# A change to a kernel

A Trainium2 kernel in raw Bass. Each change is traced through the code before it is run; then its result is given, and at the end why.

## The inputs

From the reference program:

~~~python
D_MODEL = 1024
BATCH = 1
SEQ = 256
DEPTH = 4
N_MIXERS = 3
N_A = (DEPTH + 2) // 3
N_B = (DEPTH + 1) // 3
N_C = DEPTH // 3
N_HEADS = 16
HEAD_DIM = D_MODEL // N_HEADS
D_FF = ((8 * D_MODEL // 3 + 127) // 128) * 128
ROPE_THETA = 500000.0
ROT_DIM = HEAD_DIM // 4
Q_BLOCK = 128
EPS = 1e-6
NEG = -1e30
MOBA_BLOCK = 256
MOBA_TOPK = 3
MOBA_Q_CHUNK = 32
MLA_Q_RANK = 384
MLA_KV_RANK = 256
MLA_NOPE = 64
MLA_ROPE = 32
MLA_V = 64
MLA_IN = MLA_Q_RANK + MLA_KV_RANK + MLA_ROPE
DEPTH_2 = 2
HEAD_DIM_2 = 64
DA_HEADS = 4
DA_QK = HEAD_DIM_2
DA_V = 2 * HEAD_DIM_2
DA_WIDTH = DA_HEADS * DA_V
ROT_DIM_2 = HEAD_DIM_2 // 4
SC_WIDTH = 256
SC_GROUPS = 4
CONV_W = 3
GLA_HEADS = 4
GLA_DK = 32
GLA_DV = 64
GLA_KW = GLA_HEADS * GLA_DK
GLA_VW = GLA_HEADS * GLA_DV
GLA_GATE_RANK = 16
GLA_GATE_TEMP = 16.0
GLA_CHUNK = 64
MIX_WIDTH = DA_WIDTH + SC_WIDTH + GLA_VW
IN_WIDTH = 3088
PEER_HEADS = 8
PEER_NKEYS = 128
PEER_EXPERTS = PEER_NKEYS * PEER_NKEYS
PEER_HALF = 128
PEER_TOPK = 16
def setup_inputs(seed=0):
    out = dict(first_inputs(seed))
    for name, value in second_inputs(seed + 1).items():
        if name != "x":
            out[name + "_2"] = value
    return out
def setup_inputs(seed=0):
    import zlib
    import numpy as np
    out = dict(_drawn_inputs(seed))
    spreads = {}
    factors = {'mla_q_norm': 8.0,
     'mla_kv_norm': 5.017,
     'diff_norm_2': 4.348,
     'gla_b_gate_2': 2.971,
     'gla_norm_2': 6.99,
     'norm_ffn_2': 7.541}
    for name, (base, spread) in spreads.items():
        noise = np.random.default_rng([zlib.crc32(name.encode()), seed]).standard_normal(out[name].shape)
        drawn = base * np.exp(spread * noise) if base else spread * noise
        out[name] = __import__('jax').numpy.asarray(drawn.astype(out[name].dtype))
    for name, factor in factors.items():
        out[name] = (out[name] * factor).astype(out[name].dtype)
    return out
~~~

## The kernel

This version passes the check below. Parts that the changes do not touch are left out, as marked.

~~~python
import math
from contextlib import ExitStack
import numpy as np
import concourse.bass as bass
from concourse import mybir
F32 = mybir.dt.float32
U32 = mybir.dt.uint32
I32 = mybir.dt.int32
F32R = mybir.dt.float32r
ALU = mybir.AluOpType
ACT = mybir.ActivationFunctionType
AX = mybir.AxisListType.X
P = 128
# ... lines 14 to 17 left out
HEADS = 16
# ... lines 19 to 44 left out
SPLIT = ("ffn", "sb", "moba", "peer")
NORMS = ("norm", "norm_split", "norm_final")
MIXERS = ("sb", "moba", "mla", "mix2")
# ... lines 48 to 58 left out
    used, mixed, after = 0, 0, {}
# ... lines 60 to 79 left out
    def __init__(self, kind, i=None, j=None, which=None, gain=None, last=None):
        self.kind, self.i, self.j, self.which, self.gain, self.last = kind, i, j, which, gain, last
# ... lines 82 to 96 left out
RAISES = {
    "norm": dict(square_sum=2, mean_square=2, rstd=2, normed=4, turned=4, moved_even=2,
                 moved_odd=2, gains=1),
    "norm_split": dict(square_sum=2, mean_square=2, rstd=2, normed=4, turned=4, moved_even=2,
                     moved_odd=2, gains=1, x_hi=4),
    "norm_final": dict(square_sum=2, mean_square=2, rstd=2, normed=4, gains=1),
# ... lines 103 to 108 left out
    "moba": dict(wide_hi=12, wide_lo=12, wide=12, wide_read=12, deep=4, half_deep=1, resid=4, rotated=1, turned=8, moved_even=4,
                 moved_odd=4, scores=HEADS, masked=HEADS, row_max=HEADS, exps=HEADS,
                 probs=HEADS, probs_T=HEADS, weights=HEADS, mixed=HEADS, mixed_read=HEADS),
    "mla": dict(wide=18, wide_read=18, deep=4, half_deep=1, resid=4, rotated=3, mean_square=1, rstd=1,
                turned=20, moved_even=10, moved_odd=10,
                scores=HEADS, masked=HEADS, row_max=HEADS, exps=HEADS,
                probs=HEADS, probs_T=HEADS, weights=HEADS, mixed=HEADS, mixed_read=HEADS),
    "mix2": dict(wide=14, wide_read=14, deep=4, half_deep=1, resid=4, rotated=2, mean_square=2, rstd=2,
                 turned=10, moved_even=5, moved_odd=5,
                 scores=8, masked=8, row_max=8, exps=8, probs=8, probs_T=4, weights=4,
                 mixed=4, mixed_read=4),
    "peer": dict(wide_hi=8, wide_lo=8, wide=8, wide_read=8, resid=4),
}
def plan():
    phases = []
    for i in range(DEPTH):
        phases += [Phase("norm_split", gain=("norm_ffn1", i)), Phase("ffn", which=1, i=i),
# ... lines 126 to 128 left out
    phases.append(Phase("norm_final", gain=("final_norm", None), last=False))
    for i in range(DEPTH2):
        phases += [Phase("norm", gain=("norm_mix_2", i)), Phase("mix2", i=i),
                   Phase("norm_split", gain=("norm_ffn_2", i)), Phase("peer", i=i)]
    phases.append(Phase("norm_final", gain=("norm_final_2", None), last=True))
    total = {}
    for n, ph in enumerate(phases):
        ph.n = n
        ph.at = dict(total)
        for name, count in RAISES[ph.kind].items():
            total[name] = total.get(name, 0) + count
    return phases
def build(nc, A, out, stop=None):
    phases = plan()[:stop]
    ctx = ExitStack()
    with ctx:
# ... lines 145 to 156 left out
        with ExitStack() as ffn_stage:
            def split(name, shape):
                return [ffn_stage.enter_context(nc.sbuf_tensor(f"{name}_{part}", shape, F32R))
# ... lines 160 to 220 left out
        ident = sb("ident", [P, P])
# ... lines 222 to 264 left out
        bank = [pair[i // 2][:, (i % 2) * 512:(i % 2 + 1) * 512] for i in range(8)]
        acc = [[bank[0], bank[1]], [bank[2], bank[3]]]
        work = bank[4:8]
        S = {name: sem(name) for name in (
# ... lines 269 to 272 left out
            "turned",
            "moved_even",
            "moved_odd",
# ... lines 276 to 348 left out
        def split_at(ph, j):
            return 1 - j if ph.n > 1 and phases[ph.n - 2].kind in MIXERS else j
        def splits_in_mixer(ph):
            after = phases[ph.n + 2:ph.n + 3]
# ... lines 353 to 364 left out
        def panels(ph):
# ... lines 366 to 375 left out
            if ph.kind == "mix2":
                return of("mix2", A["w_in_2"][ph.i], KT, xT)
            if ph.kind == "peer":
                return of("pq", A["peer_w_q_2"][ph.i], KT, xT)
            return []
        def out_weights(ph):
            return {"sb": lambda: A["sb_w_o"][ph.j], "moba": lambda: A["moba_w_o"][ph.j],
                    "mla": lambda: A["mla_w_o"][ph.j], "mix2": lambda: A["w_out_2"][ph.i]}[ph.kind]()
# ... lines 384 to 394 left out
        def turned_to(ph, g):
# ... lines 396 to 405 left out
            if ph.kind == "mix2":
# ... lines 407 to 413 left out
        def move_turned(eng, ph, groups, op, name):
            for g in groups:
                n = ph.at.get("turned", 0) + g
                if n % 2 != (0 if name == "moved_even" else 1):
                    continue
                parts, dst, cols = turned_to(ph, g)
                eng.wait_ge(S["turned"], seen(n + 1))
                src = work[n % 4][0:parts, 0:cols]
# ... lines 422 to 425 left out
        for ph in phases:
# ... lines 427 to 432 left out
        def splits_early(ph):
            after = phases[ph.n + 2:ph.n + 3]
# ... lines 435 to 438 left out
        def _(sp):
# ... lines 440 to 454 left out
            def panel(ph, k):
                w, kt, _, c0, n, _ = panels(ph)[k]
                load_wide(ph, k, lambda slot: [(wide_ring[:, slot, 0:kt, 0:n],
                                                w.rearrange("(k p) n -> p k n", p=P)[:, :, c0:c0 + n])])
            for ph in phases:
# ... lines 460 to 482 left out
                elif ph.kind in ("sb", "moba", "mla", "mix2", "peer"):
                    if ph.kind == "mix2" and ph.i > 0:
                        sp.wait_ge(S["row_used"], ROWS_USED * ph.i)
                        sp.wait_ge(S["row_mixed"], ROWS_MIXED * ph.i)
                    for k in range(len(panels(ph))):
                        if not (ph.kind == "peer" and k == 0):
                            panel(ph, k)
                    if ph.kind != "peer":
                        for k in range(4):
                            if ph.kind == "mix2" and k == 2 and ph.n + 2 < len(phases):
                                panel(phases[ph.n + 2], 0)
                            load_deep(ph, k, out_weights(ph))
            last = phases[-1]
            if last.kind == "norm_final":
# ... lines 497 to 504 left out
        def _(pe):
            mm = nc.tensor.matmul
            def await_wide(ph, k):
                g = ph.at.get("wide", 0) // 2 + k
                need = 16 * wide_dmas[g]
                pe.wait_ge(wide_in[g % GSLOTS], need)
            def await_deep(ph, k):
                d = ph.at.get("deep", 0) + k
                need = 16 * (d // DSLOTS + 1)
                pe.wait_ge(deep_in[d % DSLOTS], need)
            def split_mm(o, w, x, start, stop):
                mm(o, w[0], x[0], start=start, stop=False, skip_group_check=True)
                mm(o, w[0], x[1], start=False, stop=False, skip_group_check=True)
                return mm(o, w[1], x[0], start=False, stop=stop, skip_group_check=True)
            def split_products(ph):
                for k, (_, _, _, _, _, layout) in enumerate(panels(ph)):
                    for j in range(2):
                        pe.wait_ge(S["wide_lo"], ph.at["wide_lo"] + 2 * k + j + 1)
                        t = ph.at["wide"] + 2 * k + j
                        pe.wait_ge(S["wide_read"], t - 3)
                        for i in range(2):
                            for c in range(KT):
                                if layout == "T":
                                    left = [w[:, split_at(ph, j), c, i] for w in (wide_hi, wide_lo)]
                                    right = [x[:, c] for x in (x_hi, x_lo)]
                                else:
                                    left = [x[:, c, i * P:(i + 1) * P] for x in (x_hi, x_lo)]
                                    right = [w[:, split_at(ph, j), c].rearrange("p u m -> p (u m)")
                                             for w in (wide_hi, wide_lo)]
                                ins = split_mm(work[t % 4][:, i * TOK:(i + 1) * TOK], left, right,
                                               c == 0, c == KT - 1)
                        ins.then_inc(S["wide"], 1)
            def wide_products(ph):
                for k in range(len(panels(ph))):
                    if ph.kind == "mla" and k == 2:
                        pe.wait_ge(S["rotated"], ph.at["rotated"] + 1)
                        turn_groups(ph, 0, ml_c_groups)
                        pe.wait_ge(S["moved_even"], ph.at["moved_even"] + 2)
                        pe.wait_ge(S["moved_odd"], ph.at["moved_odd"] + 2)
                    for j in range(2):
                        wide_product(ph, k, j)
            def wide_product(ph, k, j):
                _, kt, src, c0, n, layout = panels(ph)[k]
                if j == 0:
                    await_wide(ph, k)
                t = ph.at["wide"] + 2 * k + j
                pe.wait_ge(S["wide_read"], seen(t - 3))
                b, w = work[t % 4], wide_ring[:, (ph.at["wide"] // 2 + k) % GSLOTS]
                if layout == "rows":
                    for c in range(kt):
                        ins = mm(b[:, 0:n], src[:, c, j * P:(j + 1) * P], w[:, c, 0:n],
                                 start=c == 0, stop=c == kt - 1)
                elif layout == "T":
                    for i in range(2):
                        m = (2 * j + i) * P
                        for c in range(kt):
                            ins = mm(b[:, i * TOK:(i + 1) * TOK], w[:, c, m:m + P], src[:, c, :],
                                     start=c == 0, stop=c == kt - 1)
                else:
                    for c in range(kt):
                        ins = mm(b[0:n, 0:P], w[:, c, 0:n], src[:, c, j * P:(j + 1) * P],
                                 start=c == 0, stop=c == kt - 1)
                ins.then_inc(S["wide"], 1)
            def deep_product(ph, k, last, lhs):
                await_deep(ph, k)
                w = deep_ring[:, (ph.at.get("deep", 0) + k) % DSLOTS]
                for t in range(TT):
                    for c in range(2):
                        for h in range(2):
                            ins = mm(acc[t][h][:, :], lhs(c)[:, t * P:(t + 1) * P],
                                     w[:, c, h * 512:(h + 1) * 512],
                                     start=k == 0 and c == 0,
                                     stop=last and c == 1, skip_group_check=True)
                    if last and t == 0:
                        ins.then_inc(S["half_deep"], 1)
                ins.then_inc(S["deep"], 1)
            def turn_groups(ph, first, groups):
                for g, tiles in enumerate(groups):
                    n = ph.at["turned"] + first + g
                    pe.wait_ge(S["moved_even" if n % 2 == 0 else "moved_odd"], seen((n - 4) // 2 + 1))
                    for i, src in enumerate(tiles):
# ... lines 586 to 592 stand in the diff
                        g = ph.at.get("turned", 0) + 2 * t + half
                        pe.wait_ge(S["moved_even" if g % 2 == 0 else "moved_odd"], seen((g - 4) // 2 + 1))
                        for i in range(4):
                            c = 4 * half + i
# ... lines 597 to 602 stand in the diff
                at = ph.at
                def gate_up(s, r=None):
                    for j in range(2):
                        n = at.get("wide_lo", 0) + 2 * s + j + 1
                        pe.wait_ge(S["wide_lo"], n if r is None else r * 8 + n)
                        t = at.get("wide", 0) + 2 * s + j
                        if r is None:
                            pe.wait_ge(S["wide_read"], seen(t - 3))
                        else:
                            pe.wait_ge(S["wide_read"], r * 8 + (t - 3))
                        for u in range(2):
                            for k in range(KT):
                                ins = split_mm(work[t % 4][:, u * TOK:(u + 1) * TOK],
                                               [w[:, split_at(ph, j), k, u] for w in (wide_hi, wide_lo)],
                                               [x[:, k] for x in (x_hi, x_lo)],
                                               k == 0, k == KT - 1)
                        ins.then_inc(S["wide"], 1)
                def down(s, r=None):
                    need = at.get("wide", 0) + 2 * (s + 1)
                    pe.wait_ge(S["wide_read"], need if r is None else r * 8 + need)
                    need = at.get("deep_lo", 0) + s + 1
                    pe.wait_ge(S["deep_lo"], need if r is None else r * 4 + need)
                    t0 = at.get("wide", 0) + 2 * s
                    panel = ((last_deep_hi, last_deep_lo) if s == FFN_STEPS - 1 else
                             (deep_hi, deep_lo))
                    for t in range(TT):
                        for c in range(2):
                            for h in range(2):
                                ins = split_mm(acc[t][h][:, :],
                                               [x[:, (t0 + c) % 4, t * P:(t + 1) * P]
                                                for x in (hid_hi, hid_lo)],
                                               [w[:, c, h * 512:(h + 1) * 512]
                                                for w in panel],
                                               s == 0 and c == 0 and r is None,
                                               s == FFN_STEPS - 1 and c == 1)
                        if s == FFN_STEPS - 1 and t == 0:
                            ins.then_inc(S["half_deep"], 1)
                    ins.then_inc(S["deep"], 1)
                for s in range(3):
                    gate_up(s)
                    if s:
                        down(s - 1)
                with pe.Fori(0, 2) as r:
                    for s in range(3, 7):
                        gate_up(s, r)
                        down(s - 1, r)
                down(FFN_STEPS - 1)
            def out_product(ph, k, src):
                deep_product(ph, k, k == 3, lambda c: src[:, 2 * k + c, :])
            def stick_breaking(ph):
                split_products(ph)
                pe.wait_ge(S["wide_read"], ph.at["wide_read"] + 12)
                at = ph.at
                def scores(h):
                    pe.wait_ge(S["masked"], seen(at.get("masked", 0) + h))
                    q, k = ([x[p0:p0 + HD, h // 2] for p0 in (0, HD)] for x in (sb_qT, sb_kT))
                    for j in range(2):
                        mm(work[j][:, 0:TOK], k[j][:, 0:P], q[j], start=True, stop=True)
                    for j in range(2):
                        mm(work[j][:, TOK:TRI], k[j][:, P:TOK], q[j][:, P:TOK], start=True,
                           stop=True).then_inc(S["scores"], 1)
                def tails(h):
                    pe.wait_ge(S["softplus"], at.get("softplus", 0) + h + 1)
                    pe.wait_ge(S["tail_read"], at.get("tail_read", 0) + h)
                    sp_ = sb_sp[:, h % 3]
                    mm(work[2][:, 0:P], later[:], sp_[:, 0:P], start=True, stop=True)
                    mm(work[2][:, P:TOK], later[:], sp_[:, P:TOK], start=True, stop=False,
                       skip_group_check=True)
                    mm(work[2][:, P:TOK], ones[:], sp_[:, TOK:TRI], start=False, stop=True,
                       skip_group_check=True)
                    mm(work[2][:, TOK:TRI], later[:], sp_[:, TOK:TRI], start=True, stop=True,
                       skip_group_check=True).then_inc(S["tail"], 1)
                for i in range(HEADS + 4):
                    if i < HEADS and i % 2 == 0:
                        scores(i)
                    if 0 <= i - 2 < HEADS:
                        tails(i - 2)
                    if 0 <= i - 3 < HEADS:
                        mix_values(ph, i - 3, sb_v, sb_w)
                    if i >= 7 and (i - 7) % 4 == 0:
                        pe.wait_ge(S["mixed_read"], seen(at.get("mixed_read", 0) + i - 3))
                        out_product(ph, (i - 7) // 4, oT)
            def mix_values(ph, h, v, w):
                pe.wait_ge(S["weights"], ph.at.get("weights", 0) + h + 1)
                pe.wait_ge(S["mixed_read"], ph.at.get("mixed_read", 0) + h)
                o, w, c = work[3][:, (h % 2) * TOK:(h % 2 + 1) * TOK], w[:, h % 2], (h // 2) * P
                mm(o[:, 0:P], v[:, 0, c:c + P], w[:, 0:P], start=True, stop=True, skip_group_check=True)
                mm(o[:, P:TOK], v[:, 0, c:c + P], w[:, P:TOK], start=True, stop=False,
                   skip_group_check=True)
                mm(o[:, P:TOK], v[:, 1, c:c + P], w[:, TOK:TRI], start=False, stop=True,
                   skip_group_check=True).then_inc(S["mixed"], 1)
            def soft_scores(ph, u, q, k):
                pe.wait_ge(S["masked"], seen(ph.at.get("masked", 0) + u - 1))
                mm(work[u % 2][:, 0:P], q[:, 0:P], k[:, 0:P], start=True, stop=True)
                mm(work[u % 2][:, P:TRI], q[:, P:TOK], k, start=True, stop=True).then_inc(S["scores"], 1)
            def soft_scores_of_two(ph, u, qk):
                pe.wait_ge(S["masked"], seen(ph.at.get("masked", 0) + u))
                (q0, k0), (q1, k1) = qk(u), qk(u + 1)
                mm(work[0][:, 0:P], q0[:, 0:P], k0[:, 0:P], start=True, stop=True)
                mm(work[1][:, 0:P], q1[:, 0:P], k1[:, 0:P], start=True, stop=True)
                mm(work[0][:, P:TRI], q0[:, P:TOK], k0, start=True, stop=True).then_inc(S["scores"], 1)
                mm(work[1][:, P:TRI], q1[:, P:TOK], k1, start=True, stop=True).then_inc(S["scores"], 1)
            def turn_probs(ph, u, n, b):
                pe.wait_ge(S["probs"], ph.at.get("probs", 0) + u + 1)
                pe.wait_ge(S["weights"], ph.at.get("weights", 0) + n)
                for i in range(3):
                    ins = nc.tensor.transpose(work[2][:, i * P:(i + 1) * P],
                                              b[:, u % b.shape[1], i * P:(i + 1) * P], ident[:])
# ... lines 711 to 724 left out
            def block_attention(ph):
# ... lines 726 to 729 left out
                pe.wait_ge(S["moved_even"], ph.at["moved_even"] + 4)
                pe.wait_ge(S["moved_odd"], ph.at["moved_odd"] + 4)
# ... lines 732 to 735 left out
            def latent_attention(ph):
# ... lines 737 to 740 left out
                pe.wait_ge(S["moved_even"], ph.at["moved_even"] + 10)
                pe.wait_ge(S["moved_odd"], ph.at["moved_odd"] + 10)
# ... lines 743 to 745 left out
            def parallel_mixer(ph):
# ... lines 747 to 751 left out
                def earlier_pairs(n):
# ... lines 753 to 756 left out
                    ins = mm(bank[2 + n // NSUB][:, at_n:at_n + 64], m2_ks[:, slot, 0:P], q,
                             start=True, stop=True, skip_group_check=True)
                    if n > NSUB:
                        ins = mm(bank[0][:, at_n:at_n + 64], m2_ks[:, slot, P:TOK], q,
                                 start=True, stop=True, skip_group_check=True)
# ... lines 762 to 766 left out
                mm(bank[0][:, 0:TOK], gate2[:, i], m2_lr[0:GLA_RANK], start=True,
# ... lines 768 to 771 left out
                for t in range(TT):
                    pe.wait_ge(S["diag_ready"], 2 * i + t + 1)
                    for ii in range(SUB):
                        ins = mm(bank[1][:, (t * SUB + ii) * 4:(t * SUB + ii) * 4 + 4],
                                 m2_diag[:, t, ii].rearrange("p n j -> p (n j)"), head_of[:],
                                 start=True, stop=True, skip_group_check=True)
# ... lines 778 to 787 left out
                for t in range(TT):
                    for h in range(GLA_HEADS):
                        o = bank[1][:, t * 256 + h * 64:t * 256 + h * 64 + 64]
                        for kt in range(t + 1):
                            ins = mm(o, m2_AT[:, 0 if t == 0 else 1 + kt, h],
                                     m2_gv[:, kt, h * 64:h * 64 + 64], start=kt == 0, stop=kt == t,
                                     skip_group_check=True)
                ins.then_inc(S["gla_mm"], 1)
                pe.wait_ge(S["moved_even"], at["moved_even"] + 2)
                pe.wait_ge(S["moved_odd"], at["moved_odd"] + 2)
                for u in range(2 * DA_HEADS + 4):
# ... lines 799 to 804 left out
                    if u >= 4 and u % 2 == 0 and u // 2 - 2 < DA_HEADS:
# ... lines 806 to 808 left out
                        o, w = work[3][:, (h % 2) * 256:(h % 2) * 256 + 256], core_c[:, h % 2]
                        v = m2_v[:, :, h * DA_V:(h + 1) * DA_V]
                        mm(o[:, 0:P], w[:, 0:P], v[:, 0], start=True, stop=True, skip_group_check=True)
                        mm(o[:, P:256], w[:, P:TOK], v[:, 0], start=True, stop=False,
                           skip_group_check=True)
                        mm(o[:, P:256], w[:, TOK:TRI], v[:, 1], start=False, stop=True,
                           skip_group_check=True).then_inc(S["mixed"], 1)
# ... lines 816 to 819 left out
                pe.wait_ge(S["moved_even"], at["moved_even"] + 4)
                pe.wait_ge(S["moved_odd"], at["moved_odd"] + 4)
# ... lines 822 to 824 left out
            def product_keys(ph):
                at, i = ph.at, ph.i
                mixer = phases[ph.n - 2].at
                pe.wait_ge(S["moved_even"], mixer["moved_even"] + 5)
                pe.wait_ge(S["moved_odd"], mixer["moved_odd"] + 5)
                def queries(h):
# ... lines 831 to 833 left out
                    for m in range(2):
                        for c in range(KT):
                            ins = split_mm(work[j][:, m * TOK:(m + 1) * TOK],
# ... lines 837 to 839 left out
                def key_scores(h):
# ... lines 841 to 843 left out
                    for t in range(TT):
                        for m in range(2):
                            o = work[2 + j][:, (2 * t + m) * P:(2 * t + m + 1) * P]
                            ins = mm(o, pk_q[:, j, m, t * P:(t + 1) * P], pk_keysT[:, m], start=True,
                                     stop=True, skip_group_check=True)
# ... lines 849 to 857 left out
                for s in range(STEPS):
# ... lines 859 to 861 left out
                    for k, n in enumerate(on_tensor(s)):
# ... lines 863 to 868 left out
                        for h in range(2):
                            ins = mm(acc[t][h][:, :], pk_diag[:, s % 2, k],
                                     row_at(ph, row)[:, h * 512:(h + 1) * 512], start=first, stop=last,
                                     skip_group_check=True)
                        ins.then_inc(S["row_mixed"], 1)
            pe.wait_ge(S["identity"], 1)
            for ph in phases:
                {"norm": norm, "norm_split": norm, "norm_final": lambda ph: None, "ffn": ffn, "sb": stick_breaking,
                 "moba": block_attention, "mla": latent_attention, "mix2": parallel_mixer,
                 "peer": product_keys}[ph.kind](ph)
        @block.scalar
        def _(act):
# ... lines 881 to 903 left out
            def norm(ph):
# ... lines 905 to 910 left out
                if ph.kind == "norm":
                    move_turned(act, ph, range(4), move, "moved_even")
                elif ph.kind == "norm_split":
                    before = phases[max(ph.n - 1, 0)]
                    early = splits_early(before) or splits_in_mixer(before)
                    if not early and ph.n + 1 < len(phases):
                        wide_half(phases[ph.n + 1], 0, 0)
                    for g in range(4):
                        n = ph.at.get("turned", 0) + g
                        act.wait_ge(S["turned"], n + 1)
                        t, half = g // 2, g % 2
                        A_(x_hi[:, 4 * half:4 * half + 4, t * P:(t + 1) * P],
                           work[n % 4][:, :].rearrange("p (a b) -> p a b", a=4),
                           ACT.Copy).then_inc(S["x_hi"], 1)
                    if ph.n + 1 < len(phases):
                        wide_half(phases[ph.n + 1], 0, 1)
# ... lines 927 to 947 left out
            def ffn(ph):
                at = ph.at
                def silu(s, j, r=None):
# ... lines 951 to 957 left out
                    A_(silu_buf[:, n % 2], work[n % 4][:, 0:TOK], ACT.Silu).then_inc(S["silu"], 1)
# ... lines 959 to 987 left out
                if splits_early(ph):
                    wide_half(phases[ph.n + 2], 0, 0)
# ... lines 990 to 1007 left out
            def first_half(ph):
                if splits_in_mixer(ph):
                    act.wait_ge(S["mixed"], ph.at.get("mixed", 0) + RAISES[ph.kind]["mixed"])
                    wide_half(phases[ph.n + 2], 0, 0)
# ... lines 1012 to 1019 left out
            def move_probs(ph, h):
                act.wait_ge(S["probs_T"], ph.at.get("probs_T", 0) + h + 1)
                act.wait_ge(S["mixed"], seen(ph.at.get("mixed", 0) + h - 1))
                A_(core_c[:, h % 2], work[2][:, 0:TRI], ACT.Copy).then_inc(S["weights"], 1)
# ... lines 1024 to 1031 left out
            def block_attention(ph):
                projections(ph)
                move_turned(act, ph, range(8), move, "moved_even")
                softmax_heads(ph)
            def latent_attention(ph):
                move_turned(act, ph, range(20), move, "moved_even")
                softmax_heads(ph)
            def take(ph, turn):
# ... lines 1040 to 1042 left out
                b, n = work[t % 4], 512
# ... lines 1044 to 1059 left out
            def parallel_mixer(ph):
# ... lines 1061 to 1093 left out
                move_turned(act, ph, range(4), move, "moved_even")
# ... lines 1095 to 1100 left out
                move_turned(act, ph, range(4, 10), move, "moved_even")
                first_half(ph)
            def product_keys(ph):
# ... lines 1104 to 1114 left out
                def copy_q(h):
                    act.wait_ge(S["wide"], at["wide"] + h + 1)
                    act.wait_ge(S["key_scores"], PK_HEADS * i + max(h - 1, 0))
                    A_(pk_q[:, h % 2].rearrange("p m t -> p (m t)"), work[h % 2][:, :],
                       ACT.Copy).then_inc(S["wide_read"], 1)
                def copy_scores(h):
                    act.wait_ge(S["key_scores"], PK_HEADS * i + h + 1)
                    A_(pk_S[:, h].rearrange("p t m n -> p (t m n)"), work[2 + h % 2][:, :],
# ... lines 1123 to 1136 left out
                for s in range(STEPS):
# ... lines 1138 to 1147 left out
                    for k, n in enumerate(on_tensor(s)):
                        A_(pk_diag[:, s % 2, k], ident[:], ACT.Copy,
                           scale=pk_coef[:, s % 2, n:n + 1]).then_inc(S["diag_made"], 1)
            for ph in phases:
                {"norm": norm, "norm_split": norm, "norm_final": norm, "ffn": ffn, "sb": stick_breaking,
                 "moba": block_attention, "mla": latent_attention, "mix2": parallel_mixer,
                 "peer": product_keys}[ph.kind](ph)
        @block.vector
        def _(dve):
# ... lines 1157 to 1167 left out
            def split_projections(ph):
                wide_half(ph, 0, 1)
                n_panels = len(panels(ph))
                for k in range(n_panels):
                    for j in range(2):
                        t = ph.at["wide"] + 2 * k + j
                        dve.wait_ge(S["wide"], t + 1)
                        b, c = work[t % 4][:, :], 4 * k + 2 * j
# ... lines 1176 to 1185 left out
            def latent_projections(ph):
                for k, (_, _, _, c0, n, layout) in enumerate(panels(ph)):
                    if ph.kind == "mla" and k == 2:
                        latent_norms(ph)
                    for j in range(2):
                        t = ph.at["wide"] + 2 * k + j
                        dve.wait_ge(S["wide"], t + 1)
                        b = work[t % 4]
# ... lines 1194 to 1252 left out
            def norm(ph):
                at = ph.at
                gslot = at.get("gains", 0) % 2
                to_resid = ph.kind == "norm_final" and not ph.last
                dve.wait_ge(gain_in[gslot], 16 * (at.get("gains", 0) // 2 + 1))
                for t in range(TT):
                    if t == 1 or ph.n == 0 or phases[ph.n - 1].kind not in ADDS:
# ... lines 1260 to 1267 left out
                if ph.kind == "norm":
                    move_turned(dve, ph, range(4), move, "moved_odd")
                elif ph.kind == "norm_split":
                    before = phases[max(ph.n - 1, 0)]
                    early = splits_early(before) or splits_in_mixer(before)
                    if not early and ph.n + 1 < len(phases):
                        wide_half(phases[ph.n + 1], 0, 0)
                    for g in range(4):
                        n = at.get("turned", 0) + g
# ... lines 1277 to 1279 left out
                        V.tensor_tensor(lo, work[n % 4][:, :].rearrange("p (a b) -> p a b", a=4),
                                        hi.bitcast(F32), ALU.subtract
                                        ).then_inc(S["moved_odd" if n % 2 else "moved_even"], 1)
# ... lines 1283 to 1286 left out
            def add_deep(ph, n, scale):
                for t in range(TT):
                    if t == 1 and ph.n + 1 < len(phases) and phases[ph.n + 1].kind in NORMS:
                        mean_square(phases[ph.n + 1], 0)
# ... lines 1291 to 1294 left out
                    for h in range(2):
                        r = resid[:, t, h * 512:(h + 1) * 512]
                        V.scalar_tensor_tensor(out=r, in0=acc[t][h][:, :], scalar=scale, in1=r,
                                               op0=ALU.mult, op1=ALU.add).then_inc(S["resid"], 1)
            def ffn(ph):
                at = ph.at
                def gated(s, j, r=None):
# ... lines 1302 to 1309 left out
                    V.tensor_tensor(hidden[:, n % 2], work[n % 4][:, TOK:2 * TOK], silu_buf[:, n % 2],
# ... lines 1311 to 1346 left out
                if splits_early(ph):
                    wide_half(phases[ph.n + 2], 0, 0)
                add_deep(ph, FFN_STEPS, 0.5)
            def mixed_out(ph, h, o):
                dve.wait_ge(S["mixed"], ph.at.get("mixed", 0) + h + 1)
                p0 = HD * (h % 2)
                V.tensor_copy(o[p0:p0 + HD, h // 2], work[3][p0:p0 + HD, (h % 2) * TOK:(h % 2 + 1) * TOK]
                              ).then_inc(S["mixed_read"], 1)
            def stick_breaking(ph):
                at = ph.at
                split_projections(ph)
                for i in range(HEADS + 3):
                    if i < HEADS:
                        dve.wait_ge(S["scores"], at.get("scores", 0) + i + 1)
                        dve.wait_ge(S["tail_read"], seen(at.get("tail_read", 0) + i - 2))
                        V.scalar_tensor_tensor(out=sb_z[:, i % 3], in0=work[i % 2][:, 0:TRI],
# ... lines 1363 to 1371 left out
                    if 0 <= i - 2 < HEADS:
# ... lines 1373 to 1375 left out
                        V.tensor_tensor(sb_arg[:, h % 2], sb_z[:, h % 3], work[2][:, 0:TRI],
# ... lines 1377 to 1379 left out
                if splits_in_mixer(ph):
                    wide_half(phases[ph.n + 2], 0, 0)
                add_deep(ph, 4, 1.0)
            def soft_mask(ph, u, scale):
                dve.wait_ge(S["scores"], ph.at.get("scores", 0) + u + 1)
                dve.wait_ge(S["exps"], seen(ph.at.get("exps", 0) + u - 1))
                V.scalar_tensor_tensor(out=core_a[:, u % 2], in0=work[u % 2][:, 0:TRI], scalar=scale,
# ... lines 1387 to 1401 left out
            def softmax_heads(ph, scale, o):
# ... lines 1403 to 1409 left out
                if splits_in_mixer(ph):
                    wide_half(phases[ph.n + 2], 0, 0)
# ... lines 1412 to 1425 left out
            def block_attention(ph):
# ... lines 1427 to 1434 left out
                move_turned(dve, ph, range(8), move, "moved_odd")
# ... lines 1436 to 1439 left out
            def latent_norms(ph):
# ... lines 1441 to 1459 left out
                move_turned(dve, ph, range(4), move, "moved_odd")
            def latent_attention(ph):
# ... lines 1462 to 1473 left out
                move_turned(dve, ph, range(4, 20), move, "moved_odd")
                softmax_heads(ph, MLA_QK ** -0.5, ml_oT)
            def parallel_mixer(ph):
# ... lines 1477 to 1557 left out
                move_turned(dve, ph, range(4), move, "moved_odd")
# ... lines 1559 to 1589 left out
                for u in range(2 * DA_HEADS + 4):
# ... lines 1591 to 1607 left out
                    if u >= 5 and u % 2 == 1:
                        h = (u - 5) // 2
                        dve.wait_ge(S["mixed"], at.get("mixed", 0) + h + 1)
                        V.tensor_copy(m2_od[:, :, h * DA_V:(h + 1) * DA_V],
                                      work[3][:, (h % 2) * 256:(h % 2) * 256 + 256].rearrange(
# ... lines 1613 to 1630 left out
                move_turned(dve, ph, range(4, 10), move, "moved_odd")
                if splits_in_mixer(ph):
                    wide_half(phases[ph.n + 2], 0, 0)
# ... lines 1634 to 1692 left out
            def product_keys(ph):
# ... lines 1694 to 1747 left out
                def add_mixed(t):
# ... lines 1749 to 1754 left out
                    for h in range(2):
                        r = resid[:, t, h * 512:(h + 1) * 512]
                        V.tensor_tensor(r, acc[t][h][:, :], r, ALU.add).then_inc(S["resid"], 1)
# ... lines 1758 to 1791 left out
            for ph in phases:
                {"norm": norm, "norm_split": norm, "norm_final": norm, "ffn": ffn, "sb": stick_breaking,
                 "moba": block_attention, "mla": latent_attention, "mix2": parallel_mixer,
                 "peer": product_keys}[ph.kind](ph)
        @block.gpsimd
        def _(pool):
# ... lines 1798 to 1804 left out
            norms = [ph for ph in phases if ph.kind in NORMS]
# ... lines 1806 to 1810 left out
            chain(G.memset(ident[:], 0.0))
            G.affine_select(out=ident[:], in_=ident[:], pattern=[[-1, P]], compare_op=ALU.not_equal,
# ... lines 1813 to 1841 left out
            def gather(ph):
# ... lines 1843 to 1845 left out
                mixer = phases[ph.n - 2].at
                for k, (table, s, n) in enumerate(ROWS):
# ... lines 1848 to 1857 left out
                    slot, _ = row_loads(i, k)
# ... lines 1859 to 1862 left out
            for ph in phases:
# ... lines 1864 to 1871 left out
                elif ph.kind == "mix2":
                    power(ph, 0, small[:, 48:56], small[:, 40:48])
                    power(ph, 1, small[:, 48:56], small[:, 40:48])
                elif ph.kind == "peer":
# ... lines 1876 to 1898 left out
~~~

## The check

Each version is built for the chip and then run in the instruction-level simulator with its race detector on. The run must end, and the outputs must be finite and agree with the reference within bounds. A version can fail by a data race, a semaphore race, a deadlock, NaN or inf, wrong values, a read of memory that it has not written, or a refusal by the build. The simulator fills memory that was never written with NaN and refuses most reads of bytes that still belong to an earlier tile. The race detector takes semaphore waits and drains, with what follows from them, as order. Queue order serves between TensorE's matmuls and transposes, except in the row-tile case below; on another engine it does not order a compute instruction's write after an earlier compute instruction's read, whatever the distance. It also counts as data races, when nothing orders them, two engines on one PSUM bank and 32-partition quadrant, reads included; two matmuls from different row tiles of one tiling mode into one bank and quadrant; and two Pool instructions in which different Q7 cores both read or both write the same 16 partitions, the cores being counted from each operand's start partition. A wait on an engine's compute instruction covers its earlier compute instructions. Most reads of SBUF or PSUM bytes last written under another tensor's name are refused, padding included.

## Change 1, to the kernel above

~~~diff
--- before.py
+++ after.py
@@ -586,7 +586,14 @@
                         ins = nc.tensor.transpose(work[n % 4][0:src.shape[1], i * P:(i + 1) * P],
                                                   src, ident[:])
                     ins.then_inc(S["turned"], 1)
+            def keep_busy(b, n):
+                for _ in range(n):
+                    mm(b[:, 0:P], ident[:], ident[:], start=True, stop=True, skip_group_check=True)
             def norm(ph):
+                if ph.n > 0:
+                    before = phases[ph.n - 1].kind
+                    g = ph.at.get("turned", 0) + 3
+                    keep_busy(work[g % 4], {"norm_final": 38, "peer": 5}.get(before, 9))
                 for t in range(TT):
                     for half in range(2):
                         pe.wait_ge(S["normed"], ph.at.get("normed", 0) + 2 * t + half + 1)
@@ -597,6 +604,7 @@
                             ins = nc.tensor.transpose(work[g % 4][:, i * P:(i + 1) * P],
                                                       xn[:, t, c * P:(c + 1) * P], ident[:])
                         ins.then_inc(S["turned"], 1)
+                keep_busy(acc[0][0], 6)
                 pe.wait_ge(S["moved_even"], ph.at.get("moved_even", 0) + 2)
                 pe.wait_ge(S["moved_odd"], ph.at.get("moved_odd", 0) + 2)
             def ffn(ph):
~~~

### Trace

1. Hunks, in order.
 - Hunk 1a adds `keep_busy(b, n)`: n matmuls of `ident` by `ident` into `b[:, 0:P]`, with no wait and no increment.
 - Hunk 1b runs at the head of the TensorE `norm` when `ph.n > 0`: 38, 5 or 9 such matmuls into `work[g % 4]`, with g = `turned` base + 3.
 - Hunk 2 adds six matmuls into `acc[0][0]` (bank 0), after the four transposed groups and before the `moved_even`/`moved_odd` waits.

2. Legality. `ident` is [128, 128] in SBUF; the output is 128 columns of one PSUM bank over all four quadrants. `pe.wait_ge(S["identity"], 1)` precedes every phase, so `ident` is written before its first use. TensorE order serves between these full-array matmuls and their neighbours.

3. Does the garbage in bank 0 meet a reader or a live sum? `add_deep` on VectorE reads `acc[0][0]` for the phase before, and its t = 0 adds precede the `normed` of t = 0. The six matmuls come after `pe.wait_ge(S["normed"], ... + 4)`, which follows those reads. Later users of the bank begin with `start=True` (`k == 0 and c == 0`, `s == 0 and c == 0 and r is None`, `mm(bank[0][:, 0:TOK], ...`), so the filler is overwritten.

4. Which bank does the head filler hit? `turned` grows by 4 per norm, 8 in moba, 20 in mla, 10 in mix2. Up to the first mix2 the norm bases are multiples of 4, giving `work[3]`. The first mix2 starts at residue 0 and ends at residue 2, so the next norm fills `work[(2+3) % 4]` = `work[1]`. The norm after the first peer also has base residue 2 and fills `work[1]`; after the second mix2 it is `work[3]` again.

5. After ffn (or norm_final behind it): are reads of `work[3]` finished? `down(FFN_STEPS - 1)` waits `wide_read` for 2·8 = 16 reads of the phase, so every gate/up bank has been consumed. The norm_final between has no TensorE work.

6. After sb: `mixed_read` is awaited at i = 19 for at + 19 − 3 = 16 heads, and the last product follows it. That covers `work[3]`, and VectorE's earlier reads with it. For moba and mla the transposed groups are covered by waits of 4 + 4 = 8 and 10 + 10 = 20; the tail of the attention loop is left out, so its `mixed_read` wait is not judged.

7. After peer, `work[1]`: ScalarE's `copy_q` reads it, then in the same queue makes `pk_diag` with `diag_made`, on which the mixing matmuls depend. The waiting lines themselves are left out, but nothing printed points to an open read.

8. After mix2: mix2 raises `turned=10, moved_even=5, moved_odd=5`. Groups 0 to 3 are moved first, then `range(4, 10)`. The printed TensorE waits are `at["moved_even"] + 2` and `+ 4`, with the same for odd. A value of +4 means groups 0, 2, 4, 6 and 1, 3, 5, 7. Groups 8 and 9 remain uncovered.

9. Which banks do they hold? In the first mix2, with start residue 0, group 8 is in `work[0]` and group 9 in `work[1]`. Group 9 is odd, so VectorE reads `work[1]` in `move_turned(dve, ph, range(4, 10), move, "moved_odd")`. The following norm's filler writes exactly `work[1]`. In the second mix2, start residue 2 puts group 9 in `work[3]`, and the filler is `work[3]`.

10. Does another wait order that read before the filler? `deep_product` waits on `deep_in`, a DMA semaphore. In norm, the `normed` waits and `(g - 4) // 2 + 1` guard the transposes; group base + 3 would wait for group 9's move, but both stand below the filler. `product_keys` waits for `mixer["moved_odd"] + 5` only in the phase after. Lines 822 to 824 are left out; on the printed lines the last wait is +4.

11. Consequence: a TensorE write and a VectorE read on the same bank and all quadrants, unordered. The Trainium skill's PSUM page says that two engines on one bank and quadrant collide, and the hardware does not arbitrate. If the filler lands before the copy, group 9's data is destroyed as well, but the unordered pair is met first.

12. Weighing: no wait is added that could deadlock, and no semaphore changes. The one open place is the filler after mix2, against VectorE's move of group 9. The forecast is a data race on that bank, with the reservation that an unseen line could wait for +5.

Verdict before the run: it fails with a data race (chance of passing: 17 in 100).

### Result

The version failed with a data race.

~~~text
PsumBankConflict: PSUM bank conflict (core 0): PE WRITE(pair2) and the earlier DVE READ(pair2) both use PSUM bank 5, partitions 0-31, and nothing orders them: the earlier instruction is DVE instruction #1714 and engine PE is only synchronized with DVE instructions through #1713.
Prior Instruction I-21537 : DVE TensorCopy wait:S[turned]>=90 out=[dt.float32@pk_keysT_set+128:[[256, 128], [1, 128]]] in=[dt.float32@pair2_set+512:[[1024, 128], [1, 128]]]  update:S[moved_odd]++1
Current Instruction I-12674 :  PE Matmult out=[dt.float32@pair2_set+512:[[1024, 128], [1, 128]]] in=[dt.float32@ident_set:[[128, 128], [1, 128]], dt.float32@ident_set:[[128, 128], [1, 128]]] start_tensor_calc=True stop_tensor_calc=True tile_size=(128, 128) tile_position=(0, 0) 
~~~

## Trying a fix

Steps 8 to 11 found it: DVE instruction #1714, waiting `S[turned]>=90`, is group 9's copy from `work[1]`, bank 5 at `pair2_set+512`; PE knows DVE only through #1713. The head filler needs the `moved_odd` total, 90 / 2 = 45, before its first write.

~~~diff
--- before.py
+++ after.py
@@ -594,4 +594,5 @@
                     before = phases[ph.n - 1].kind
                     g = ph.at.get("turned", 0) + 3
+                    pe.wait_ge(S["moved_odd"], ph.at["moved_odd"])
                     keep_busy(work[g % 4], {"norm_final": 38, "peer": 5}.get(before, 9))
                 for t in range(TT):
~~~

The filler's bank last held turned group base - 1, always odd after an even base, so the `moved_odd` total covers its VectorE copy in both mix2 layers. The transposes of group base + 3 already wait for this same value, and earlier phases supply it without the filler, so no deadlock is expected. The open risk is a hidden reader of `work[1]` after peer or of bank 0, whose waits are partly left out. Chance of passing: 88 in 100.

The patched version passed the check.

The pass confirms that this wait orders group 9's copy before the filler and uncovers no second fault in the simulator; the patched version was not run on a chip. It cures the fault. On the printed waits it adds order after mix2 alone, since elsewhere TensorE has already awaited the same `moved_odd` total. It gives up the overlap of that filler with group 9's copy and keeps every filler matmul.

## Why change 1 failed

The deciding rule is that two engines may not be unordered on one bank and quadrant, as the message and the Trainium skill's PSUM page have it. Before the change, the wait `seen((g - 4) // 2 + 1)` above the transposes guarded the bank. That page lets a chip be harmed: an overlap raises an error and can give the reader wrong data, and a filler ahead of the copy would overwrite the turned keys.

The trace in hindsight. Steps 8 to 10 decided it. Step 5 is false in "`wide_read` for 2·8 = 16 reads": `gate_up` runs 3 + 2·4 = 11 steps, so the last `down` waits for 2·11 = 22; its conclusion stands. Steps 6, 7 and 10 left open the unseen lines of the moba and mla loops, the peer and the end of mix2. The message settles step 10, since TensorE had no wait that covered group 9's move, and it bears out the residue 0 that step 4 assumed. The patched version's pass settles 6 and 7 for the simulator.

To carry over. When filler matmuls are put ahead of a phase's first guarded PSUM write, work out which bank and quadrants they hit, here from the running group count, and check that every earlier access to them by another engine is ordered before the filler, not merely before the later write.
